# Hand-over from the branches stage to the merge stage: loading and splitting the first chunk of the conv branch output

A Trainium2 kernel in raw Bass, reviewed for correctness before it was run.

## The reference

~~~python
import jax, jax.numpy as jnp
from jax import lax
import numpy as np
D_MODEL = 1024
BATCH = 1
SEQ = 128
DEPTH = 1
DEC_BATCH = 1
DEC_SEQ = 1024
PAST_LEN = 128
GRID_W = 64
CONV_WIDTH = 1024
HGRN_HEADS = 8
HGRN_DK = 128
HGRN_DV = 128
HGRN_KW = HGRN_HEADS * HGRN_DK
HGRN_VW = HGRN_HEADS * HGRN_DV
CHUNK = 32
N_EXPERTS = 16
EC_CAPACITY_FACTOR = 2
D_EXPERT = 1024
EPS = 1e-6
PROJ_WIDTHS = (CONV_WIDTH, CONV_WIDTH, CONV_WIDTH, HGRN_KW, HGRN_KW, HGRN_KW,
               HGRN_VW, HGRN_VW, D_MODEL, D_MODEL)
PROJ_TOTAL = sum(PROJ_WIDTHS)
kernel_name = "hybrid_diffusion_conv_hgrn2_ec_moe_step"
def rmsnorm(x, g):
    xf = x.astype(jnp.float32)
    y = xf * lax.rsqrt(jnp.mean(xf * xf, axis=-1, keepdims=True) + EPS)
    return (y * g.astype(jnp.float32)).astype(x.dtype)
def split_proj(p):
    offs, acc = [], 0
    for w in PROJ_WIDTHS[:-1]:
        acc += w
        offs.append(acc)
    return jnp.split(p, offs, axis=-1)
def short_conv(u, w, b, row_w):
    B, T, Ch = u.shape
    ur = u.reshape(B, T // row_w, row_w, Ch)
    up = jnp.pad(ur, ((0, 0), (0, 0), (1, 1), (0, 0)))
    y = up[:, :, :-2] * w[0] + up[:, :, 1:-1] * w[1] + up[:, :, 2:] * w[2] + b
    return y.reshape(B, T, Ch)
def hgrn2_scan(q, logf, v, s0):
    B, T, H, K = q.shape
    N = T // CHUNK
    k = -jnp.expm1(logf)
    causal = jnp.tril(jnp.ones((CHUNK, CHUNK), dtype=bool))[None, :, :, None, None]
    def to_chunks(a):
        return jnp.moveaxis(a.reshape(B, N, CHUNK, H, a.shape[-1]), 1, 0)
    def step(S, inp):
        qc, lc, kc, vc = inp
        bcum = jnp.cumsum(lc, axis=1)
        o_inter = jnp.einsum('bchk,bhkv->bchv', qc * jnp.exp(bcum), S)
        diff = bcum[:, :, None] - bcum[:, None, :]
        decay = jnp.exp(jnp.where(causal, diff, -jnp.inf))
        attn = jnp.einsum('btshk,bshk->bhts', qc[:, :, None] * decay, kc)
        o_intra = jnp.einsum('bhts,bshv->bthv', attn, vc)
        blast = bcum[:, -1]
        S_new = jnp.exp(blast)[..., None] * S + jnp.einsum(
            'bshk,bshv->bhkv', kc * jnp.exp(blast[:, None] - bcum), vc)
        return S_new, o_inter + o_intra
    S, o = lax.scan(step, s0, (to_chunks(q), to_chunks(logf), to_chunks(k), to_chunks(v)))
    o = jnp.moveaxis(o, 0, 1).reshape(B, T, H, v.shape[-1])
    return o, S
def hgrn2_branch(q_raw, zf, zb, i_raw, g_raw, lb, onorm, s0):
    B, T, _ = q_raw.shape
    f32 = jnp.float32
    q = jax.nn.silu(q_raw.astype(f32)).reshape(B, T, HGRN_HEADS, HGRN_DK)
    v = i_raw.astype(f32).reshape(B, T, HGRN_HEADS, HGRN_DV)
    logf_f = jnp.log(lb[0] + (1.0 - lb[0]) * jax.nn.sigmoid(zf.astype(f32)))
    logf_b = jnp.log(lb[1] + (1.0 - lb[1]) * jax.nn.sigmoid(zb.astype(f32)))
    logf_f = logf_f.reshape(B, T, HGRN_HEADS, HGRN_DK)
    logf_b = logf_b.reshape(B, T, HGRN_HEADS, HGRN_DK)
    s0 = s0.astype(f32)
    o_f, S_f = hgrn2_scan(q, logf_f, v, s0[:, 0])
    o_b, S_b = hgrn2_scan(q[:, ::-1], logf_b[:, ::-1], v[:, ::-1], s0[:, 1])
    o = o_f + o_b[:, ::-1]
    o = o * lax.rsqrt(jnp.mean(o * o, axis=-1, keepdims=True) + EPS)
    o = o * onorm.astype(f32).reshape(HGRN_HEADS, HGRN_DV)
    o = o * jax.nn.silu(g_raw.astype(f32)).reshape(B, T, HGRN_HEADS, HGRN_DV)
    return o.reshape(B, T, HGRN_VW), jnp.stack([S_f, S_b], axis=1)
def expert_choice_ffn(h, w_router, w_g, w_u, w_d):
    B, T, D = h.shape
    cap = EC_CAPACITY_FACTOR * T // N_EXPERTS
    aff = jax.nn.softmax(jnp.einsum('btd,de->bte', h.astype(jnp.float32),
                                    w_router.astype(jnp.float32)), axis=-1)
    top_w, top_idx = lax.top_k(jnp.swapaxes(aff, 1, 2), cap)
    bidx = jnp.arange(B)[:, None, None]
    xs = h[bidx, top_idx]
    hid = jax.nn.silu(jnp.einsum('becd,edf->becf', xs, w_g)) * jnp.einsum('becd,edf->becf', xs, w_u)
    ys = jnp.einsum('becf,efd->becd', hid, w_d) * top_w[..., None].astype(h.dtype)
    return jnp.zeros_like(h).at[bidx, top_idx].add(ys.astype(h.dtype))
def trunk_layer(x, cond, s0, row_w, lb, w_ada, b_ada, norm1, w_in, conv_w, conv_b,
                onorm, w_out_a, w_out_b, w_o, norm2, w_router, w_e_gate, w_e_up, w_e_down):
    D = x.shape[-1]
    mod = (jnp.dot(jax.nn.silu(cond), w_ada) + b_ada).reshape(-1, 1, 6 * D)
    sh1, sc1, g1, sh2, sc2, g2 = jnp.split(mod, 6, axis=-1)
    h = rmsnorm(x, norm1) * (1.0 + sc1) + sh1
    x_in, bg, cg, q, zf, zb, iv, og, ga, gb = split_proj(jnp.dot(h, w_in))
    ya = jnp.dot(bg * short_conv(cg * x_in, conv_w, conv_b, row_w), w_out_a)
    ob, S = hgrn2_branch(q, zf, zb, iv, og, lb, onorm, s0)
    yb = jnp.dot(ob.astype(x.dtype), w_out_b)
    mix = jnp.dot(jax.nn.sigmoid(ga) * ya + jax.nn.sigmoid(gb) * yb, w_o)
    x = x + g1 * mix
    h2 = rmsnorm(x, norm2) * (1.0 + sc2) + sh2
    x = x + g2 * expert_choice_ffn(h2, w_router, w_e_gate, w_e_up, w_e_down)
    return x, S
def setup_inputs(seed: int = 0) -> dict:
    key = jax.random.key(seed)
    ks = jax.random.split(key, 24)
    n = jax.random.normal
    D = D_MODEL
    return {
        'x_prompt': n(ks[0], (BATCH, SEQ, D), jnp.float32),
        'x_sample': n(ks[1], (DEC_BATCH, DEC_SEQ, D), jnp.float32),
        'state_hgrn': 0.5 * n(ks[2], (DEC_BATCH, DEPTH, 2, HGRN_HEADS, HGRN_DK, HGRN_DV), jnp.float32),
        'c': n(ks[3], (DEC_BATCH, D), jnp.float32),
        'c_ctx': n(ks[4], (D,), jnp.float32),
        'w_ada': 0.5 * D ** -0.5 * n(ks[5], (DEPTH, D, 6 * D), jnp.float32),
        'b_ada': 0.02 * n(ks[6], (DEPTH, 6 * D), jnp.float32),
        'norm1': 1.0 + 0.05 * n(ks[7], (DEPTH, D), jnp.float32),
        'w_in': D ** -0.5 * n(ks[8], (DEPTH, D, PROJ_TOTAL), jnp.float32),
        'conv_w': 0.5 * n(ks[9], (DEPTH, 3, CONV_WIDTH), jnp.float32),
        'conv_b': 0.02 * n(ks[10], (DEPTH, CONV_WIDTH), jnp.float32),
        'hgrn_lb': 0.1 * n(ks[11], (2, DEPTH + 1, HGRN_KW), jnp.float32),
        'hgrn_onorm': 1.0 + 0.05 * n(ks[12], (DEPTH, HGRN_VW), jnp.float32),
        'w_out_a': CONV_WIDTH ** -0.5 * n(ks[13], (DEPTH, CONV_WIDTH, D), jnp.float32),
        'w_out_b': HGRN_VW ** -0.5 * n(ks[14], (DEPTH, HGRN_VW, D), jnp.float32),
        'w_o': D ** -0.5 * n(ks[15], (DEPTH, D, D), jnp.float32),
        'norm2': 1.0 + 0.05 * n(ks[16], (DEPTH, D), jnp.float32),
        'w_router': D ** -0.5 * n(ks[17], (DEPTH, D, N_EXPERTS), jnp.float32),
        'w_e_gate': D ** -0.5 * n(ks[18], (DEPTH, N_EXPERTS, D, D_EXPERT), jnp.float32),
        'w_e_up': D ** -0.5 * n(ks[19], (DEPTH, N_EXPERTS, D, D_EXPERT), jnp.float32),
        'w_e_down': D_EXPERT ** -0.5 * n(ks[20], (DEPTH, N_EXPERTS, D_EXPERT, D), jnp.float32),
        'final_norm': 1.0 + 0.05 * n(ks[21], (D,), jnp.float32),
    }
def reference(x_prompt, x_sample, state_hgrn, c, c_ctx, w_ada, b_ada, norm1, w_in, conv_w,
              conv_b, hgrn_lb, hgrn_onorm, w_out_a, w_out_b, w_o, norm2, w_router,
              w_e_gate, w_e_up, w_e_down, final_norm):
    lb_all = jnp.cumsum(jax.nn.softmax(hgrn_lb.astype(jnp.float32), axis=1), axis=1)
    B_p, T_p, _ = x_prompt.shape
    xp = x_prompt
    xs = x_sample
    s_zero = jnp.zeros((B_p, 2, HGRN_HEADS, HGRN_DK, HGRN_DV), jnp.float32)
    ctx_states = []
    for l in range(DEPTH):
        shared = (lb_all[:, l], w_ada[l], b_ada[l], norm1[l], w_in[l], conv_w[l], conv_b[l],
                  hgrn_onorm[l], w_out_a[l], w_out_b[l], w_o[l], norm2[l], w_router[l],
                  w_e_gate[l], w_e_up[l], w_e_down[l])
        xp, S_ctx = trunk_layer(xp, c_ctx, s_zero, T_p, *shared)
        ctx_states.append(S_ctx.astype(x_prompt.dtype))
        xs, _ = trunk_layer(xs, c, state_hgrn[:, l], GRID_W, *shared)
    y_prompt = rmsnorm(xp, final_norm)
    y_sample = rmsnorm(xs, final_norm)
    new_state_hgrn = jnp.stack(ctx_states, axis=1)
    return (y_prompt, y_sample, new_state_hgrn)
_drawn_inputs = setup_inputs
def setup_inputs(seed=0):
    import zlib
    import numpy as np
    out = dict(_drawn_inputs(seed))
    spreads = {}
    factors = {'state_hgrn': 8.0, 'conv_b': 8.0, 'hgrn_onorm': 8.0, 'norm2': 5.164}
    for name, (base, spread) in spreads.items():
        noise = np.random.default_rng([zlib.crc32(name.encode()), seed]).standard_normal(out[name].shape)
        drawn = base * np.exp(spread * noise) if base else spread * noise
        out[name] = __import__('jax').numpy.asarray(drawn.astype(out[name].dtype))
    for name, factor in factors.items():
        out[name] = (out[name] * factor).astype(out[name].dtype)
    return out
~~~

## The kernel before

This version passed the check below.

Parts that the change does not touch are left out, as marked.

~~~python
from contextlib import ExitStack
import numpy as np
import concourse.bass as bass
from concourse import mybir
from concourse.alu_op_type import AluOpType as ALU
ACT = mybir.ActivationFunctionType
AX = mybir.AxisListType
F32 = mybir.dt.float32
F32R = mybir.dt.float32r
U32 = mybir.dt.uint32
BF16 = mybir.dt.bfloat16
ds = bass.ds
P = 128
D = 1024
KT = D // P
TL = 8
TN = TL + 1
CTX = TL
T = TN * P
NCH = 3
CH = T // NCH
ROW = 64
NH = 8
GW = 256
NE = 16
CAP_L = 2 * TL * P // NE
CAP_C = 2 * P // NE
EPS = 1e-6
PARTS = [(0, 0), (1, 0), (0, 1)]
W_SPLIT = 10 * NH
C_ID = 0
C_MK = C_ID + P
C_IOTA = C_MK + 2 * P
C_TOK = C_IOTA + P
C_END = C_TOK + 2 * TN
NCOL = 11
# ... lines 37 to 58 left out
def trunk(nc, x_prompt, x_sample, state, cond, c_ctx, w_ada, b_ada, norm1, w_in, conv_w, conv_b,
# ... lines 60 to 62 left out
    with ctx:
        stage_sems = []
        def lasting(name):
            return nc.alloc_semaphore(name)
        def sem(name):
            stage_sems.append(nc.alloc_semaphore(name))
# ... lines 69 to 73 left out
        def scratch(name, shape):
            return nc.dram_tensor(name, shape, F32, kind="Internal").ap()
        mod_d = scratch("mod_d", [2, 4, D])
        ya_d = scratch("ya_d", [D, T])
        ob_d = scratch("ob_d", [D, T])
        sg_d = scratch("sg_d", [2, D, T])
# ... lines 80 to 82 left out
        PS = [ctx.enter_context(nc.psum_tensor(f"bank{i}", [P, 512], F32)) for i in range(8)]
# ... lines 84 to 86 left out
        CST = keep("CST", [P, C_END])
        IDENT = CST[:, C_ID:C_ID + P]
        A1T = keep("A1T", [P, KT, 2])
        SH1T = keep("SH1T", [P, KT, 2])
        CW = keep("CW", [P, KT, NCOL])
        CT = keep("CT", [P, KT, 2])
        W_OFF = keep.at
        W = keep("W", [P, 5, 2, KT, P], F32R)
        W_FULL = nc.alloc_sbuf_tensor_at("W_FULL", [P, 5, 2, KT, P], F32, offset=W_OFF)
        HT_OFF = keep.at
        HT = keep("HT", [P, 2, KT, T], F32R)
        HT_FULL = nc.alloc_sbuf_tensor_at("HT_FULL", [P, 2, KT, T], F32, offset=HT_OFF)
        after_h = keep.at
        we_in = [lasting(f"we_in{i}") for i in range(8)]
        const_in = lasting("const_in")
        passed = {e: lasting(f"passed_{e}") for e in ("sp", "pool")}
        def settled(eng):
            eng.sem_inc(passed["pool" if eng is nc.gpsimd else "sp"], 1)
        weights_in = [lasting(f"weights_in{i}") for i in range(5)]
        wo_in = lasting("wo_in")
        w_hi = lasting("w_hi")
        w_lo = lasting("w_lo")
        SLOT = KT * GW * 4
        WF = nc.alloc_sbuf_tensor_at("WF", [P, 8, 2, D], F32, offset=W_OFF)
        ORDER_W = [(kind, e, kp) for e in range(-1, NE) for kind in "gdu" for kp in range(4)]
        ORDER_W = [(kind, e + (kind != "d"), kp) for kind, e, kp in ORDER_W]
        ORDER_W = [w for w in ORDER_W if 0 <= w[1] < NE]
        WED_OFF = HT_OFF + KT * T * 4
        WED = nc.alloc_sbuf_tensor_at("WED", [P, 4, KT, GW], F32, offset=WED_OFF)
        pro = Region(nc, after_h, hi)
        early = Region(nc, W_OFF + 3 * 2 * KT * P * 4, HT_OFF)
        CWR = early("CWR", [5, D])
        CR = early("CR", [2, D])
        CE = early("CE", [2, D])
        AW = pro("AW", [P, 4, KT, 512])
        BIX = pro("BIX", [P, 4, P])
        NIX = pro("NIX", [P, 2, P])
        MODX = pro("MODX", [P, 4, P])
        LBI = pro("LBI", [16, 2, P])
        LBM = pro("LBM", [16, P])
        LBO = pro("LBO", [16, 2, P])
        LBS = pro("LBS", [16, P])
        XT = pro("XT", [P, 2, D])
        XJ = pro("XJ", [P, D])
        XN = pro("XN", [P, 2, D])
        XS = pro("XS", [P, TN])
        XR = pro("XR", [P, TN])
# ... lines 134 to 165 left out
        XI, BG, CG, Q, ZF, ZB, IV, OG, GA, GB = (i * D for i in range(10))
        def wload(eng, slot, src, col):
            eng.dma_start(W_FULL[:, slot, 1], src[:, :, ds(col, P)]).then_inc(weights_in[slot], 16)
        def normal_rows(t, half):
            return PS[4 + half + 2 * (t % 2)][:].rearrange("p (k n) -> p k n", k=4), \
                HT_FULL[:, 1, 4 * half:4 * half + 4, t * P:(t + 1) * P]
        def chunk_parts(n):
            lo_, hi_ = n * CH, (n + 1) * CH
# ... lines 174 to 200 left out
        def opening_act(act):
# ... lines 202 to 213 left out
            for t in range(TN + 1):
# ... lines 215 to 226 left out
                if t > 0:
                    src, dst = normal_rows(t - 1, 1)
                    act.wait_ge(xt_t, 2 * t)
                    nc.scalar.activation(dst, src, ACT.Copy).then_inc(xt_act, 1)
            def high(slot):
                act.wait_ge(weights_in[slot], 16)
                nc.scalar.activation(W[:, slot, 0], W_FULL[:, slot, 1], ACT.Copy).then_inc(w_hi, 1)
            high(0)
            act.wait_ge(mod_ct, 1)
            act.sem_inc(gate_read, 6)
            for n in range(NCH):
                cols = slice(n * CH, (n + 1) * CH)
                for k in range(4, KT):
                    for lo_, hi_, c in chunk_parts(n):
                        h = HT_FULL[:, 1, k, lo_:hi_]
                        ins = nc.scalar.activation(h, h, ACT.Identity, bias=SH1T[:, k, c:c + 1],
                                                   scale=A1T[:, k, c:c + 1])
                ins.then_inc(full_act, 1)
                act.wait_ge(full_dve, n + 1)
                nc.scalar.activation(HT[:, 0, 0:4, cols], HT_FULL[:, 1, 0:4, cols], ACT.Copy).then_inc(h_hi, 1)
                act.wait_ge(full_act, n + 1)
                nc.scalar.activation(HT[:, 0, 4:KT, cols], HT_FULL[:, 1, 4:KT, cols], ACT.Copy).then_inc(h_hi, 1)
                if n < 2:
                    high(1 + n)
# ... lines 251 to 293 left out
        def opening_vector(dve):
# ... lines 295 to 323 left out
            for t in range(TN + 1):
# ... lines 325 to 330 left out
                if t > 0:
                    src, dst = normal_rows(t - 1, 0)
                    dve.wait_ge(xt_t, 2 * t - 1)
                    nc.vector.tensor_copy(dst, src).then_inc(xt_dve, 1)
            dve.wait_ge(rows_in, 128)
            dve.wait_ge(ada_mm, 4)
# ... lines 337 to 350 left out
            for n in range(NCH):
# ... lines 352 to 360 left out
                for half in range(2):
                    ks = slice(4 * half, 4 * half + 4)
                    dve.wait_ge(h_hi, 2 * n + half + 1)
                    nc.vector.tensor_tensor(HT[:, 1, ks, cols], HT_FULL[:, 1, ks, cols],
                                            HT[:, 0, ks, cols].bitcast(F32), ALU.subtract).then_inc(h_lo, 1)
                if n < 2:
                    low(1 + n)
# ... lines 368 to 378 left out
        XW = P + 1
        QT = br("QT", [P, T])
        OGT = br("OGT", [P, T])
        KK = br("KK", [P, 2, T])
        X = br("X", [P, 2, TN, XW])
        V = br("V", [P, TN, P])
        SS = br("SS", [P, 2, TL, P])
        SC = br("SC", [P, 2, P])
        RM = br("RM", [P, 3 * XW])
        ZS = br("ZS", [P, 2, CH])
        QR = br("QR", [P, 2, CH])
        VT = br("VT", [P, 2, CH])
        KH = br("KH", [P, 2, 2, 2, P])
        KHT = br("KHT", [P, 2, 4, P])
        G = br("G", [P, 2, 2, 5, 2 * P])
        SM2 = br("SM2", [P, 2, P])
        SM = br("SM", [P, 2, P])
        ON = br("ON", [P, 2, P])
        OB = br("OB", [P, 2, P])
        CU = br("CU", [P, 2, CH])
        CC = br("CC", [P, 2, CH])
        CY = br("CY", [P, 2, CH])
        CWP = br("CWP", [P, NCOL])
        DEC = br("DEC", [P, 2, TN])
        SSQ = br("SSQ", [P, 1])
        RST = br("RST", [P, 1])
        SQJ = br("SQJ", [P, P])
        SGT = QR
        EDGE, NEAR, QUARTER, HALF, BACK = range(5)
        F_STEPS = [(kind, n) for kind in "fwvqo" for n in range(NCH)]
        A_STEPS = [(kind, n) for n in range(NCH) for kind in "xcb"]
        G_STEPS = [(kind, n) for kind in "gh" for n in range(NCH)]
        STEPS = F_STEPS + A_STEPS + G_STEPS
        NS = len(STEPS)
# ... lines 413 to 415 left out
        PAIRS = [(2 * m, min(2, TN - 2 * m)) for m in range((TN + 1) // 2)]
        NP = len(PAIRS)
        FILL = [2, 2, 2, 1, 2, 1, 1, 1, 3]
# ... lines 419 to 493 left out
        def expert_rows(eng, q):
            kind, e, kp = ORDER_W[q]
            src = w_e_v["dgu".index(kind)][:, e, 2 * kp:2 * kp + 2, :]
            eng.dma_start(WF[:, q % 8], src).then_inc(we_in[q % 8], 16)
        def step_no(step):
            return STEPS.index(step)
        def release(eng, g, j):
# ... lines 501 to 506 left out
        SPLITS = [3, 4, 0, 1, 2, 3, 4, 0, 1, 2]
        SPLIT_AT_Z = {1: [0], 3: [1]}
        SPLIT_AT_T = {0: [5], 2: [6], 5: [7], 6: [8], 7: [9]}
# ... lines 510 to 536 left out
        with nc.Block() as block:
            @block.sync
            def _(sp):
                opening_sync(sp)
                def head(g, last):
# ... lines 542 to 546 left out
                    for slot, (last_use, off) in enumerate(
                            ((("f", NCH - 1), XI), (("w", NCH - 1), CG), (("v", NCH - 1), BG),
                             (("q", NCH - 1), GA), (("o", NCH - 1), GB))):
                        sp.wait_ge(product, g * NS + step_no(last_use) + 1)
                        wload(sp, slot, w_in_v, g * P + off)
                    def after(j):
                        kind, n = STEPS[j]
                        if kind == "b":
                            sp.wait_ge(bg_read, g * 3 + n + 1)
                            sp.dma_start(ya_d[ds(g * P, P), n * CH:(n + 1) * CH], CY[:, n % 2]) \
                              .then_inc(ya_out[n % 2], 16)
                        if kind in "gh":
                            i = n + (NCH if kind == "h" else 0)
# ... lines 560 to 562 left out
                        if n == NCH - 1 and kind in "xcbgh":
                            slot = "xcbgh".index(kind)
                            sp.wait_ge(product, g * NS + j + 1)
                            if last and slot < 4:
                                wload(sp, slot, w_oa_v, slot * P)
# ... lines 568 to 585 left out
                    for i in range(2):
                        sp.wait_ge(ya_out[i], g * 16 * (2 - i) + 16 * (2 - i))
                        sp.wait_ge(ob_out[i], g * 16 * (5 - i) + 16 * (5 - i))
                        sp.wait_ge(sg_out[i], g * 48 + 48)
# ... lines 590 to 599 left out
            def _(pe):
                def product_step(g, j):
# ... lines 602 to 613 left out
                    for i, (a, b) in enumerate(PARTS):
                        if first and b == 1:
                            pe.wait_ge(h_lo, 2 * at + 2)
                        for k in range(KT):
                            ins = nc.tensor.matmul(bank[:, 0:CH], W[:, slot, a, k, :],
                                                   HT[:, b, k, at * CH:(at + 1) * CH],
                                                   start=(i == 0 and k == 0), stop=(i == 2 and k == KT - 1))
                    ins.then_inc(product, 1)
                def values_t(g, n):
                    pe.wait_ge(v_read, g * 3 + n + 1)
# ... lines 624 to 650 left out
                def score(g, t):
# ... lines 652 to 656 left out
                    both, back = PS[6 + t % 2][:, 0:P], PS[6 + t % 2][:, P:2 * P]
                    def block_of(out, of, level_k, level_q, ks, qs, size):
                        return nc.tensor.matmul(out[ks:ks + size, qs:qs + size],
                                                of[:, level_k, base + ks:base + ks + size],
# ... lines 661 to 733 left out
            def _(act):
                def high(g, i):
                    slot = SPLITS[i]
                    act.wait_ge(weights_in[slot], g * 32 + 16 * loads_of(slot, i))
                    nc.scalar.activation(W[:, slot, 0], W_FULL[:, slot, 1], ACT.Copy).then_inc(w_hi, 1)
                def sigmoid_z(g, i):
                    b = ZS[:, i % 2]
                    act.wait_ge(product, g * NS + i + 1)
                    if i >= 2:
                        act.wait_ge(k_made, g * 6 + i - 1)
# ... lines 744 to 759 left out
                def values(g, n):
                    act.wait_ge(v_t, g * 3 + n + 1)
                    nc.scalar.activation(V[:, 3 * n:3 * n + 3].rearrange("p t n -> p (t n)"),
                                         PS[2 + n % 2][:, 0:CH], ACT.Copy).then_inc(v_made, 1)
                def keys_exp(g, k):
                    if k == 0:
# ... lines 766 to 773 left out
                def keys(g, k):
# ... lines 775 to 777 left out
                    nc.scalar.activation(KHT[:, k % 2].rearrange("p i n -> p (i n)"), PS[3 - k % 2][:],
                                         ACT.Copy).then_inc(kht_made, 1)
                def level_exp(g, m, d):
                    t0, n = PAIRS[m]
# ... lines 782 to 795 left out
                def sigmoid_qo(g, j):
                    i = j - 9
                    b = QR[:, i % 2]
                    act.wait_ge(product, g * NS + j + 1)
                    if i < 2:
                        act.wait_ge(head_stored, g + 1)
# ... lines 802 to 808 left out
                def sigmoid_gate(g, j):
                    i = j - step_no(("g", 0))
                    b = SGT[:, i % 2]
                    act.wait_ge(product, g * NS + j + 1)
                    if i >= 2:
                        act.wait_ge(sg_out[i % 2], g * 48 + 16 * (i // 2))
# ... lines 815 to 821 left out
                def conv_act(g, j):
                    kind, i = STEPS[j]
                    if kind == "x":
                        act.wait_ge(product, g * NS + j + 1)
                        if i >= 2:
                            act.wait_ge(conv_done, g * 3 + i - 1)
                        nc.scalar.activation(CU[:, i % 2], PS[j % 2][:, 0:CH], ACT.Copy).then_inc(x_read, 1)
                    elif kind == "c":
                        act.wait_ge(cg_read, g * 3 + i + 1)
# ... lines 831 to 901 left out
            def _(dve):
# ... lines 903 to 917 left out
                def value_read(g, n):
                    dve.wait_ge(product, g * NS + 6 + n + 1)
                    if n >= 2:
                        dve.wait_ge(v_t, g * 3 + n - 1)
# ... lines 922 to 939 left out
                def update(g, i):
# ... lines 941 to 952 left out
                    for d in range(2):
                        here = tile_of(s, d)
                        there = here + (1 if d == 0 else -1)
                        ins = nc.vector.scalar_tensor_tensor(
                            SS[:, d, there, :], SS[:, d, here, :], DEC[:, d, here:here + 1],
                            src[:, d * P:(d + 1) * P], ALU.mult, ALU.add)
                    ins.then_inc(state_upd, 1)
                def diffs_back(g, m):
# ... lines 961 to 1011 left out
                def conv_dve(g, j):
# ... lines 1013 to 1015 left out
                    if kind == "c":
                        dve.wait_ge(product, g * NS + j + 1)
                        dve.wait_ge(x_read, g * 3 + i + 1)
                        nc.vector.tensor_tensor(u, u, PS[j % 2][:, 0:CH], ALU.mult).then_inc(cg_read, 1)
                    if kind == "b":
# ... lines 1021 to 1035 left out
                        dve.wait_ge(conv_done, g * 3 + i + 1)
                        dve.wait_ge(product, g * NS + j + 1)
                        if i >= 2:
                            dve.wait_ge(ya_out[0], g * 32 + 16)
                        else:
                            dve.wait_ge(head_stored, g + 1)
# ... lines 1042 to 1045 left out
                opening_vector(dve)
                dve.sem_inc(ob_made, 1)
                dve.wait_ge(x_zero, 2)
                with dve.Fori(0, NH) as g:
                    nc.vector.tensor_scalar(CWP[:].unsqueeze(1), CW[:, ds(g, 1), :], 1.0, None, ALU.mult) \
                      .then_inc(cols_made, 1)
# ... lines 1052 to 1115 left out
            def _(pool):
# ... lines 1117 to 1143 left out
                pool.wait_ge(x_zero, 2)
                with pool.Fori(0, NH) as g:
                    pool.wait_ge(o_t, g * TN + 1)
                    tail_diff(g, 0)
                    tail_diff(g, 1)
                    diffs_ahead(g, 0)
                    tail_diff(g, 2)
                    tail_diff(g, 3)
                    edge_back(g, 0)
                    diffs_ahead(g, 1)
                    edge_back(g, 1)
                    for m in range(2, NP):
                        diffs_ahead(g, m)
                        if m < NP - 1:
                            edge_back(g, m)
        if upto == "branches":
            return
        next_stage()
        MIX = nc.alloc_sbuf_tensor_at("MIX", [P, KT, T], F32, offset=hi - KT * T * 4)
        YO = nc.alloc_sbuf_tensor_at("YO", [P, 2, KT, T], F32R, offset=HT_OFF)
        mg = Region(nc, after_h, hi - KT * T * 4)
        YO_FULL = nc.alloc_sbuf_tensor_at("YO_FULL", [P, 2, KT, T], F32, offset=HT_OFF)
        OBL_FULL = nc.alloc_sbuf_tensor_at("OBL_FULL", [P, KT, T], F32, offset=mg.at)
        OBL = mg("OBL", [P, KT, T], F32R)
        GL = mg("GL", [P, 4, CH])
        MP = mg("MP", [P, 2, CH])
        BI = mg("BI", [P, 16, 64])
        NI = mg("NI", [P, 4, 64])
        AM = nc.alloc_sbuf_tensor_at("AM", [P, KT, GW], F32, offset=W_OFF + 4 * SLOT)
        NB = 2 * KT
        def mod_weights(eng, b):
            eng.dma_start(AM[:], w_ada_v[:, :, 2 * D + b * GW:2 * D + (b + 1) * GW]).then_inc(am_in, 16)
        ch_in = [sem(f"ch_in{i}") for i in range(2 * NCH)]
        ch_hi = sem("ch_hi")
        ch_lo = sem("ch_lo")
        sg_in = [sem(f"sg_in{i}") for i in range(4)]
        sg_used = sem("sg_used")
        m_product = sem("m_product")
        m_part = sem("m_part")
        m_a = sem("m_a")
        m_sum = sem("m_sum")
        am_in = sem("am_in")
        am_mm = sem("am_mm")
        am_row = sem("am_row")
        am_fix = sem("am_fix")
        bi_in = sem("bi_in")
        bi_zero = sem("bi_zero")
        mod_out = sem("mod_out")
        g2_out = sem("g2_out")
        with nc.Block() as block:
            @block.sync
            def _(sp):
                for p, (dst, src) in enumerate(((YO_FULL[:, 1], ya_d), (OBL_FULL[:], ob_d))):
                    for n in range(NCH):
                        cols = slice(n * CH, (n + 1) * CH)
                        sp.dma_start(dst[:, :, cols],
                                     src.rearrange("(k p) t -> p k t", p=P)[:, :, cols]) \
                          .then_inc(ch_in[p * NCH + n], 16)
                    if p == 0:
                        mod_weights(sp, 0)
                sp.wait_ge(bi_zero, 1)
                for j in range(4):
                    sp.dma_start(BI[32 * j:32 * j + 2],
                                 b_ada[0, 2 * D:6 * D].rearrange("(b j i) -> j b i", j=4, i=64)[j]
                                 .partition_broadcast(2)).then_inc(bi_in, 16)
                    sp.dma_start(NI[32 * j:32 * j + 2],
                                 norm2[0].rearrange("(b j i) -> j b i", j=4, i=64)[j]
                                 .partition_broadcast(2)).then_inc(bi_in, 16)
                for b in range(4, NB):
                    sp.wait_ge(am_mm, b - 3)
                    mod_weights(sp, b - 3)
                    sp.wait_ge(m_product, (b - 3) * NCH)
                    wload(sp, b % 4, w_oa_v if b < KT else w_ob_v, (b % KT) * P)
                    if b == KT + 3:
                        for slot in range(4):
                            sp.dma_start(WED[:, slot], w_o_v[:, :, slot * GW:(slot + 1) * GW]).then_inc(wo_in, 16)
                for b in range(NB - 3, NB):
                    sp.wait_ge(am_mm, b)
                    mod_weights(sp, b)
            @block.gpsimd
            def _(pool):
                with pool.Fori(0, NB // 4) as s:
                    for j in range(4 * NCH):
                        m, n = j // NCH, j % NCH
                        pool.wait_ge(sg_used, s * 4 * NCH + j + 1)
                        settled(pool)
                        pool.dma_start(GL[:, j % 4], sg_flat[ds(s * 4 * P + m * P, P), n * CH:(n + 1) * CH]) \
                            .then_inc(sg_in[j % 4], 16)
            @block.tensor
            def _(pe):
# ... lines 1234 to 1238 left out
                        for j in range(4):
                            ins = nc.tensor.matmul(PS[4 + b % 2][32 * j:32 * j + 2, 0:64], CT[:, k, :],
                                                   AM[:, k, 64 * j:64 * j + 64],
                                                   start=(k == 0), stop=(k == KT - 1))
                    ins.then_inc(am_mm, 1)
                for p in range(2):
                    for s in range(2):
                        for m in range(4):
                            for n in range(NCH):
                                j = m * NCH + n
                                step = s * 4 * NCH + (p * KT * NCH + j)
                                if n == 0:
                                    pe.wait_ge(w_lo, s * 4 + (W_SPLIT + p * KT + m + 1))
                                if m == 0:
                                    pe.wait_ge(ch_hi, p * NCH + n + 1)
                                pe.wait_ge(sg_used, step + 1)
                                for i, (a, b) in enumerate(PARTS):
                                    src = OBL[:] if (p, b) == (1, 1) else YO[:, b]
                                    if m == 0 and b == 1:
                                        pe.wait_ge(ch_lo, p * NCH + n + 1)
                                    for k in range(KT):
                                        ins = nc.tensor.matmul(PS[j % 4][:, 0:CH], W[:, m, a, k, :],
                                                               src[:, k, n * CH:(n + 1) * CH],
                                                               start=(i == 0 and k == 0),
                                                               stop=(i == 2 and k == KT - 1))
                                ins.then_inc(m_product, 1)
                                if n == 0:
                                    mod_rows(p * KT + 4 * s + m)
            @block.scalar
            def _(act):
                def chunk(i):
                    cols = slice(i % NCH * CH, (i % NCH + 1) * CH)
                    src = YO_FULL[:, 1] if i < NCH else OBL_FULL[:]
                    act.wait_ge(ch_in[i], 16)
                    if i >= NCH:
                        act.wait_ge(m_product, (KT - 1) * NCH + (i - NCH) + 1)
                    nc.scalar.activation(YO[:, 0, :, cols], src[:, :, cols], ACT.Copy).then_inc(ch_hi, 1)
                def mod_store(act, v):
                    if v == 2:
                        act.wait_ge(am_fix, 1)
                    else:
                        act.wait_ge(am_row, 4 * v + 4)
                    for j in range(4):
                        act.dma_start(mod_d[:, v, :].rearrange("c (b j i) -> j c b i", j=4, i=64)[j],
                                      BI[32 * j:32 * j + 2, 4 * v:4 * v + 4]).then_inc(g2_out if v == 3 else mod_out, 16)
                for i in range(NCH):
                    chunk(i)
                for b in range(3, NB):
                    act.wait_ge(weights_in[b % 4], 16 * (2 * NH + 1 + b // 4))
                    nc.scalar.activation(W[:, b % 4, 0], W_FULL[:, b % 4, 1], ACT.Copy).then_inc(w_hi, 1)
                    if b == KT + 2:
                        for i in range(NCH, 2 * NCH):
                            chunk(i)
                    if b in (7, 11):
                        mod_store(act, b // 4 - 1)
                for v in (2, 3):
                    mod_store(act, v)
                act.wait_ge(mod_out, 192)
                act.wait_ge(g2_out, 64)
            @block.vector
            def _(dve):
                def chunk(i):
                    cols = slice(i % NCH * CH, (i % NCH + 1) * CH)
                    if i < NCH:
                        dst, full = YO[:, 1, :, cols], YO_FULL[:, 1, :, cols]
                    else:
                        dst, full = OBL[:, :, cols], OBL_FULL[:, :, cols]
                    dve.wait_ge(ch_hi, i + 1)
                    nc.vector.tensor_tensor(dst, full, YO[:, 0, :, cols].bitcast(F32),
                                            ALU.subtract).then_inc(ch_lo, 1)
                def gate(s, p, m, n):
                    j = m * NCH + n
                    step = s * 4 * NCH + (p * KT * NCH + j)
                    out = MIX[:, 4 * s + m:4 * s + m + 1, n * CH:(n + 1) * CH]
                    dve.wait_ge(m_product, step + 1)
                    dve.wait_ge(sg_in[j % 4], s * 48 + (p * 96 + 16 * (j // 4) + 16))
                    if p == 0:
                        ins = nc.vector.tensor_tensor(out, PS[j % 4][:, 0:CH].unsqueeze(1),
                                                      GL[:, j % 4].unsqueeze(1), ALU.mult)
                        ins.then_inc(sg_used, 1)
                    else:
                        part = MP[:, j % 2]
                        nc.vector.tensor_tensor(part, PS[j % 4][:, 0:CH], GL[:, j % 4], ALU.mult) \
                          .then_inc(sg_used, 1)
                        dve.wait_ge(sg_used, step + 5)
                        nc.vector.tensor_tensor(out, out, part.unsqueeze(1), ALU.add).then_inc(m_sum, 1)
                def low(s, b):
                    dve.wait_ge(w_hi, s * 4 + (W_SPLIT + b + 1))
                    nc.vector.tensor_tensor(W[:, b % 4, 1], W_FULL[:, b % 4, 1],
                                            W[:, b % 4, 0].bitcast(F32), ALU.subtract).then_inc(w_lo, 1)
                def mod_rows(b):
                    if b == 0:
                        dve.wait_ge(bi_in, 128)
                    dve.wait_ge(am_mm, b + 1)
                    nc.vector.tensor_tensor(BI[0:98, b], PS[4 + b % 2][0:98, 0:64], BI[0:98, b],
                                            ALU.add).then_inc(am_row, 1)
                    if b == 11:
                        dve.wait_ge(am_row, 12)
                        nc.vector.scalar_tensor_tensor(BI[0:98, 8:12], BI[0:98, 8:12], 1.0, NI[0:98],
                                                       ALU.add, ALU.mult).then_inc(am_fix, 1)
                nc.vector.memset(BI[:], 0.0)
                nc.vector.memset(NI[:], 0.0).then_inc(bi_zero, 1)
                dve.sem_inc(sg_used, 4)
                for i in range(NCH):
                    chunk(i)
                for s in range(2):
                    for m in range(4):
                        low(s, m + 3)
                        for n in range(NCH):
                            gate(s, 0, m, n)
                            if n == 0:
                                mod_rows(4 * s + m)
                for i in range(NCH, 2 * NCH):
                    chunk(i)
                dve.wait_ge(sg_used, 4 + KT * NCH)
                for s in range(2):
                    for m in range(4):
                        if KT + 4 * s + m + 3 < NB:
                            low(s, KT + m + 3)
# ... lines 1358 to 1363 left out
        TB = mx("TB", [P, TN, NE + 1, 5], BF16)
        POST = mx("POST", [P, TN, NE + 1])
        after_tables = mx.at
        TA = mx("TA", [P, TN, NE + 1])
        H2T = mx("H2T", [P, KT, P])
        AFT = mx("AFT", [NE, T])
        WR = mx("WR", [P, KT, NE])
        WOH = nc.alloc_sbuf_tensor_at("WOH", [P, 4, KT, GW], F32R, offset=W_OFF + 4 * SLOT)
        WOL = nc.alloc_sbuf_tensor_at("WOL", [P, 4, KT, GW], F32R, offset=WED_OFF)
        MIXL = nc.alloc_sbuf_tensor_at("MIXL", [P, KT, T], F32R, offset=hi - KT * T * 4)
# ... lines 1374 to 1378 left out
        XL = mx("XL", [P, 2, D])
        X1 = mx("X1", [P, 2, D])
        H2 = mx("H2", [P, 2, D])
        MH_FULL = nc.alloc_sbuf_tensor_at("MH_FULL", [P, 2, D], F32, offset=mx.at)
        MH = mx("MH", [P, 2, KT, P], F32R)
        RS2 = mx("RS2", [P, 2, TN])
        SMX = mx("SMX", [P, 3, TN])
        LEX = mx("LEX", [P, 2, NE])
        sl = Region(nc, hi - KT * T * 4, hi)
        WK = sl("WK", [NE, T])
        SEL = sl("SEL", [NE, T])
        CUM = sl("CUM", [NE, T])
        M8 = sl("M8", [NE, 2, 8])
        TR = sl("TR", [P, TN, NE + 1])
# ... lines 1393 to 1425 left out
        ORDER = list(range(TN))
        with nc.Block() as block:
# ... lines 1428 to 1543 left out
            def _(act):
                def mix_high(i):
                    t = ORDER[i]
                    if i >= 2:
                        act.wait_ge(n2_sq, i - 1)
                    nc.scalar.activation(MH[:, i % 2], MIX[:, :, t * P:(t + 1) * P], ACT.Copy).then_inc(mix_hi, 1)
                act.wait_ge(wo_in, 64)
                mix_high(0)
                for slot in range(4):
                    nc.scalar.activation(WOH[:, slot], WED[:, slot], ACT.Copy).then_inc(wo_hi, 1)
                mix_high(1)
                for i in range(TN + 1):
# ... lines 1556 to 1577 left out
                    if i < TN:
                        if i:
                            act.wait_ge(logits, i)
                        for h in range(2):
                            act.wait_ge(h2_t, 2 * i + h + 1)
                            nc.scalar.activation(H2T[:, 4 * h:4 * h + 4, :].rearrange("p k n -> p (k n)"),
                                                 PS[4 + h][:], ACT.Copy).then_inc(h2_sb, 1)
            @block.vector
            def _(dve):
# ... lines 1587 to 1674 left out
        NX = CAP_L + CAP_C
        ex = Region(nc, after_tables, hi)
        CX = ex("CX", [P, P + 1])
        G2 = ex("G2", [P, D])
        G2C = ex("G2C", [P, GW])
        OH = ex("OH", [P, TN, P], BF16)
        IDX = ex("IDX", [P, 3, NE], U32)
        TW = ex("TW", [P, 2, NE])
        TOK4 = ex("TOK4", [P, 1])
        XG = ex("XG", [P, D])
        XC = ex("XC", [P, GW])
        XH = ex("XH", [P, 2, KT, CAP_L], F32R)
        XL2 = ex("XL2", [P, 2, KT, CAP_L], F32R)
        XCT = ex("XCT", [P, 2, 2, P])
        SG = ex("SG", [P, D])
        SGC = ex("SGC", [P, GW])
        HH = ex("HH", [P, KT, CAP_L], F32R)
        HL = ex("HL", [P, KT, CAP_L], F32R)
        HC = ex("HC", [P, 2, P])
        YS = ex("YS", [P, D])
        YC = ex("YC", [P, GW])
        NR_ = 5
        WH = ex("WH", [P, NR_, 2, D], F32R)
        WL = ex("WL", [P, NR_, 2, D], F32R)
        h2_quarters = h2_d.rearrange("t (a n) -> (t a) n", a=4)
        FN = ex("FN", [P, D])
        OHT = ex("OHT", [P, TN, P])
        TOKF = ex("TOKF", [P, 2])
# ... lines 1703 to 1741 left out
        LAST = NE - 1
        NQ = len(ORDER_W)
        LEAD = 3
# ... lines 1745 to 1751 left out
        with nc.Block() as block:
# ... lines 1753 to 1907 left out
            def _(act):
                def high(q):
                    act.wait_ge(we_in[q % 8], 16 * (q // 8 + 1))
                    if q >= NR_:
                        act.wait_ge(used, q - NR_ + 1)
                    nc.scalar.activation(WH[:, q % NR_], WF[:, q % 8], ACT.Copy).then_inc(h_made, 1)
                def rows_high(e):
                    for h in range(2):
# ... lines 1916 to 1918 left out
                        nc.scalar.activation(XH[:, e % 2, 4 * h:4 * h + 4], PS[h][:].rearrange("p (k n) -> p k n", k=4),
                                             ACT.Copy).then_inc(xh_made, 1)
                def hidden_high(e):
                    if e:
                        done(act, "d", e - 1)
                    for h in range(2):
                        act.wait_ge(hid_t, 3 * e + h + 1)
                        nc.scalar.activation(HH[:, 4 * h:4 * h + 4], PS[2 + h][:].rearrange("p (k n) -> p k n", k=4),
                                             ACT.Copy).then_inc(hh_made, 1)
                    act.wait_ge(hid_t, 3 * e + 3)
                    nc.scalar.activation(HC[:], PS[7][:, 0:GW].rearrange("p (c n) -> p c n", c=2),
                                         ACT.Copy).then_inc(hh_made, 1)
                def sigmoid(e):
                    done(act, "g", e)
# ... lines 1933 to 1935 left out
                    for b, src in parts:
                        nc.scalar.activation(b, src, ACT.Exp, scale=-1.0).then_inc(g_exp, 1)
                    for i, b in enumerate((SG[:], SGC[:])):
                        act.wait_ge(g_exp, 3 * e + i + 2)
# ... lines 1940 to 1973 left out
            def _(dve):
# ... lines 1975 to 2009 left out
                def hidden(e):
                    done(dve, "u", e)
                    dve.wait_ge(g_silu, 3 * e + 3)
                    for b, src in ((SG[:, 0:512], PS[2][:]), (SG[:, 512:D], PS[3][:]), (SGC[:], PS[7][:, 0:GW])):
                        nc.vector.tensor_tensor(b, b, src, ALU.mult).then_inc(hid, 1)
                def hidden_low(e):
                    for h in range(2):
# ... lines 2017 to 2019 left out
                def silu(e):
                    for i, (b, src) in enumerate(((SG[:, 0:512], PS[0][:]), (SG[:, 512:D], PS[1][:]),
                                                  (SGC[:], PS[6][:, 0:GW]))):
                        dve.wait_ge(g_sig, 2 * e + (2 if i == 2 else 1))
                        nc.vector.tensor_tensor(b, b, src, ALU.mult).then_inc(g_silu, 1)
                def results(e):
                    done(dve, "d", e)
# ... lines 2027 to 2100 left out
_INS = ['x_prompt', 'x_sample', 'state_hgrn', 'c', 'c_ctx', 'w_ada', 'b_ada', 'norm1', 'w_in', 'conv_w', 'conv_b',
        'hgrn_lb', 'hgrn_onorm', 'w_out_a', 'w_out_b', 'w_o', 'norm2', 'w_router', 'w_e_gate', 'w_e_up',
        'w_e_down', 'final_norm']
_OUTS = [((1, P, D), 'float32'), ((1, TL * P, D), 'float32'), ((1, 1, 2, D // P, P, P), 'float32')]
def kernel(**inputs):
# ... lines 2106 to 2112 left out
    args = [nc.dram_tensor(name, a.shape, _mybir.dt.from_np(a.dtype), kind="ExternalInput").ap()
            for name, a in arrays.items()]
    for i, (shape, dtype) in enumerate(_OUTS):
        dt = _mybir.dt.from_np(_np.dtype(dtype))
        args.append(nc.dram_tensor(f"out_{i}_dram", shape, dt, kind="ExternalOutput").ap())
# ... lines 2118 to 2121 left out
~~~

## The change

The merge stage used to begin by waiting for the first third of `ya_d` to come back from DRAM. The new version has the pool queue fetch that chunk at the end of the branches stage, once the last projection has finished with `HT`, so the transfer overlaps the tail of that stage. In the merge stage the rounding of chunk 0 into its high part is shared, with ScalarE taking the first four k-tiles and VectorE the last four. The memsets of `BI` and `NI` move behind chunk 0 so that the first matmul can start sooner.

~~~diff
--- before.py
+++ after.py
@@ -103,8 +103,9 @@
         def settled(eng):
             eng.sem_inc(passed["pool" if eng is nc.gpsimd else "sp"], 1)
         weights_in = [lasting(f"weights_in{i}") for i in range(5)]
         wo_in = lasting("wo_in")
+        ya_in = lasting("ya_in")
         w_hi = lasting("w_hi")
         w_lo = lasting("w_lo")
         SLOT = KT * GW * 4
         WF = nc.alloc_sbuf_tensor_at("WF", [P, 8, 2, D], F32, offset=W_OFF)
@@ -1155,8 +1156,13 @@
                     for m in range(2, NP):
                         diffs_ahead(g, m)
                         if m < NP - 1:
                             edge_back(g, m)
+                pool.wait_ge(product, NH * NS)
+                for i in range(2):
+                    pool.wait_ge(ya_out[i], NH * 16 * (2 - i))
+                pool.dma_start(HT_FULL[:, 1, :, 0:CH], ya_d.rearrange("(k p) t -> p k t", p=P)[:, :, 0:CH]) \
+                    .then_inc(ya_in, 16)
         if upto == "branches":
             return
         next_stage()
         MIX = nc.alloc_sbuf_tensor_at("MIX", [P, KT, T], F32, offset=hi - KT * T * 4)
@@ -1172,9 +1178,10 @@
         AM = nc.alloc_sbuf_tensor_at("AM", [P, KT, GW], F32, offset=W_OFF + 4 * SLOT)
         NB = 2 * KT
         def mod_weights(eng, b):
             eng.dma_start(AM[:], w_ada_v[:, :, 2 * D + b * GW:2 * D + (b + 1) * GW]).then_inc(am_in, 16)
-        ch_in = [sem(f"ch_in{i}") for i in range(2 * NCH)]
+        ch_in = [ya_in] + [sem(f"ch_in{i}") for i in range(1, 2 * NCH)]
+        ch_hi0 = sem("ch_hi0")
         ch_hi = sem("ch_hi")
         ch_lo = sem("ch_lo")
         sg_in = [sem(f"sg_in{i}") for i in range(4)]
         sg_used = sem("sg_used")
@@ -1193,15 +1200,15 @@
         with nc.Block() as block:
             @block.sync
             def _(sp):
                 for p, (dst, src) in enumerate(((YO_FULL[:, 1], ya_d), (OBL_FULL[:], ob_d))):
-                    for n in range(NCH):
+                    for n in range(1 - p, NCH):
                         cols = slice(n * CH, (n + 1) * CH)
                         sp.dma_start(dst[:, :, cols],
                                      src.rearrange("(k p) t -> p k t", p=P)[:, :, cols]) \
                           .then_inc(ch_in[p * NCH + n], 16)
-                    if p == 0:
-                        mod_weights(sp, 0)
+                        if p == 0 and n == 1:
+                            mod_weights(sp, 0)
                 sp.wait_ge(bi_zero, 1)
                 for j in range(4):
                     sp.dma_start(BI[32 * j:32 * j + 2],
                                  b_ada[0, 2 * D:6 * D].rearrange("(b j i) -> j b i", j=4, i=64)[j]
@@ -1250,8 +1257,10 @@
                                 if n == 0:
                                     pe.wait_ge(w_lo, s * 4 + (W_SPLIT + p * KT + m + 1))
                                 if m == 0:
                                     pe.wait_ge(ch_hi, p * NCH + n + 1)
+                                if step == 0:
+                                    pe.wait_ge(ch_hi0, 1)
                                 pe.wait_ge(sg_used, step + 1)
                                 for i, (a, b) in enumerate(PARTS):
                                     src = OBL[:] if (p, b) == (1, 1) else YO[:, b]
                                     if m == 0 and b == 1:
@@ -1271,9 +1280,10 @@
                     src = YO_FULL[:, 1] if i < NCH else OBL_FULL[:]
                     act.wait_ge(ch_in[i], 16)
                     if i >= NCH:
                         act.wait_ge(m_product, (KT - 1) * NCH + (i - NCH) + 1)
-                    nc.scalar.activation(YO[:, 0, :, cols], src[:, :, cols], ACT.Copy).then_inc(ch_hi, 1)
+                    ks = slice(0, KT if i else KT // 2)
+                    nc.scalar.activation(YO[:, 0, ks, cols], src[:, ks, cols], ACT.Copy).then_inc(ch_hi, 1)
                 def mod_store(act, v):
                     if v == 2:
                         act.wait_ge(am_fix, 1)
                     else:
@@ -1302,8 +1312,12 @@
                     if i < NCH:
                         dst, full = YO[:, 1, :, cols], YO_FULL[:, 1, :, cols]
                     else:
                         dst, full = OBL[:, :, cols], OBL_FULL[:, :, cols]
+                    if i == 0:
+                        dve.wait_ge(ch_in[0], 16)
+                        nc.vector.tensor_copy(YO[:, 0, KT // 2:KT, cols], full[:, KT // 2:KT]).then_inc(ch_hi0, 1)
+                        dve.wait_ge(ch_hi0, 1)
                     dve.wait_ge(ch_hi, i + 1)
                     nc.vector.tensor_tensor(dst, full, YO[:, 0, :, cols].bitcast(F32),
                                             ALU.subtract).then_inc(ch_lo, 1)
                 def gate(s, p, m, n):
@@ -1335,12 +1349,13 @@
                     if b == 11:
                         dve.wait_ge(am_row, 12)
                         nc.vector.scalar_tensor_tensor(BI[0:98, 8:12], BI[0:98, 8:12], 1.0, NI[0:98],
                                                        ALU.add, ALU.mult).then_inc(am_fix, 1)
+                dve.sem_inc(sg_used, 4)
+                chunk(0)
                 nc.vector.memset(BI[:], 0.0)
                 nc.vector.memset(NI[:], 0.0).then_inc(bi_zero, 1)
-                dve.sem_inc(sg_used, 4)
-                for i in range(NCH):
+                for i in range(1, NCH):
                     chunk(i)
                 for s in range(2):
                     for m in range(4):
                         low(s, m + 3)
~~~

## The check

The check is the build for the chip, then a run in the instruction-level simulator with its race detector on. The run must end, and the outputs must be finite and agree with the reference within bounds. The ways it can end:

A. it passes
B. a data race: two accesses to the same memory (SBUF, PSUM or DRAM) that nothing orders, a PSUM bank conflict among them
C. a semaphore race: a wait that different increments can meet, or an increment or clear that is not ordered with a wait and can change what the wait sees
D. deadlock or hang: instructions wait on each other for ever, whether the build finds the cycle, the simulator stops, or the run times out
E. NaN or inf turns up in an output or on the way
F. wrong values: finite, but they differ from the reference by more than the check allows
G. a read of memory that was never written or still holds another tile's data, or an access out of bounds
H. the build refuses the kernel: no space, an operand or instruction that the hardware rules do not allow, or a check of the builder such as low-precision accumulation
I. the chip stops the program with an error

## The review, before the run

**Early write into HT (highest risk).** The pool DMA fills `HT_FULL[:, 1, :, 0:CH]`, which holds the low part of h, while other engines are still in the branches block.
- The late readers are the product matmuls, whose operand is `HT[:, b, k, ...]`. Each step ends in `ins.then_inc(product, 1)`.
- NS is 15 + 9 + 6 = 30, so `pool.wait_ge(product, NH * NS)` waits for 240. That is the value the last step of head 7 reaches (7·30 + 30), so every matmul read has retired.
- The opening's ScalarE and VectorE accesses to `HT[:, 1]` precede `h_lo`. PE waits on that with `2 * at + 2`, so the order reaches pool through PE.
- The visible branch buffers sit in `br`, not in HT.

**DRAM read of ya_d.** Per head, chunks 0 and 2 add 32 to `ya_out[0]` and chunk 1 adds 16 to `ya_out[1]`. Over eight heads that makes 256 and 128, exactly `NH * 16 * (2 - i)`. Both waits ask for the full total, so no mixture of partial DMA completions can satisfy them early.

**Progress.** The new waits follow pool's `Fori`, so all pool work for the other engines is already issued. No engine's section in that block waits for the new DMA.

**In flight across the barrier.** `ya_in` is `lasting`, so it is not in `stage_sems`. `weights_in` already crosses this boundary in the same way. It receives one increment of 16, and both consumers wait for 16: ScalarE's `act.wait_ge(ch_in[i], 16)` and VectorE's `dve.wait_ge(ch_in[0], 16)`. `YO_FULL` has the offset and shape of `HT_FULL`, so the bytes line up. The other SP loads write disjoint columns.

**SP loop.** `range(1 - p, NCH)` gives n = 1, 2 for p = 0 and n = 0, 1, 2 for p = 1. That covers `ch_in[1..5]` once each. `mod_weights(sp, 0)` runs once, at n = 1.

**Split of chunk 0.**
- ScalarE writes `YO[:, 0, 0:4]` and VectorE writes `YO[:, 0, 4:8]`, so the two are disjoint.
- The in-place subtract overwrites `YO[:, 1]` only after `ch_hi0 >= 1` and `ch_hi >= 1`, so both reads of the source and both writes of the high part have finished. The wait on its own copy covers the same-engine read-after-write, which the Trainium skill's VectorE page says is not safe without a semaphore.
- PE waits for `ch_hi` and, at `step == 0`, for `ch_hi0`. Later steps inherit this in program order.
- `ch_hi` still totals 6, so its other thresholds hold.

**Reuse later.** ScalarE's chunk 3 overwrites `YO[:, 0]` in these columns after `m_product >= 22`. Step 21 is the last p = 0 use of n = 0, and PE had waited for `ch_hi0` before it. `WED` overlays `HT[:, 1]` but is loaded only after `m_product >= 24`.

**VectorE reordering.** Chunk 0 needs only `ya_in` and ScalarE's first copy. SP issues all its ya and ob loads before `bi_zero`, so the delayed memsets close no cycle. `mod_rows(0)` still waits for `bi_in` at 128, and those DMAs follow `bi_zero`. `sg_used` still starts with 4.

**Numerics and build.** The second half's high part now comes from a VectorE `tensor_copy` from F32 to F32R instead of a ScalarE Copy. The low part is the difference from the value actually stored, so the split stays consistent if the engine rounds on output as it does for the existing F32R subtracts. The slices are [P, 4, 384] on both sides. Stage semaphores are unchanged in number, and one lasting semaphore is added.

The place that deserves the least trust is the pool DMA, which replaces a full barrier with three waits. The merge loop's pool DMA uses `settled(pool)` and this one does not, but SP's static DMAs do without it too. The counts close.

Chances: A 87%, B 4%, C 2%, D 1%, E 1%, F 2%, G 1%, H 2%, I 0%.

Forecast: A

## The result

The version read memory that it had not written, or went out of bounds.

~~~text
RuntimeError: Attempt to read data for sbuf tensor YO_FULL_10515 (id: 61) accessed memory that's potentially conflicting with
  - HT_FULL_57 (line 98, 
~~~

## The repair

A later version passed the same check. Against the failing version:

~~~diff
--- before.py
+++ after.py
@@ -1271,19 +1271,19 @@
                                                                start=(i == 0 and k == 0),
                                                                stop=(i == 2 and k == KT - 1))
                                 ins.then_inc(m_product, 1)
                                 if n == 0:
                                     mod_rows(p * KT + 4 * s + m)
             @block.scalar
             def _(act):
                 def chunk(i):
                     cols = slice(i % NCH * CH, (i % NCH + 1) * CH)
-                    src = YO_FULL[:, 1] if i < NCH else OBL_FULL[:]
+                    src = HT_FULL[:, 1] if i == 0 else YO_FULL[:, 1] if i < NCH else OBL_FULL[:]
                     act.wait_ge(ch_in[i], 16)
                     if i >= NCH:
                         act.wait_ge(m_product, (KT - 1) * NCH + (i - NCH) + 1)
                     ks = slice(0, KT if i else KT // 2)
                     nc.scalar.activation(YO[:, 0, ks, cols], src[:, ks, cols], ACT.Copy).then_inc(ch_hi, 1)
                 def mod_store(act, v):
                     if v == 2:
                         act.wait_ge(am_fix, 1)
                     else:
@@ -1308,18 +1308,19 @@
             @block.vector
             def _(dve):
                 def chunk(i):
                     cols = slice(i % NCH * CH, (i % NCH + 1) * CH)
                     if i < NCH:
                         dst, full = YO[:, 1, :, cols], YO_FULL[:, 1, :, cols]
                     else:
                         dst, full = OBL[:, :, cols], OBL_FULL[:, :, cols]
                     if i == 0:
+                        full = HT_FULL[:, 1, :, cols]
                         dve.wait_ge(ch_in[0], 16)
                         nc.vector.tensor_copy(YO[:, 0, KT // 2:KT, cols], full[:, KT // 2:KT]).then_inc(ch_hi0, 1)
                         dve.wait_ge(ch_hi0, 1)
                     dve.wait_ge(ch_hi, i + 1)
                     nc.vector.tensor_tensor(dst, full, YO[:, 0, :, cols].bitcast(F32),
                                             ALU.subtract).then_inc(ch_lo, 1)
                 def gate(s, p, m, n):
                     j = m * NCH + n
                     step = s * 4 * NCH + (p * KT * NCH + j)
~~~

## Which parts matter

Each of these was run through the same check:

- only the part of the repair at lines 1280 to 1280 (from `src = YO_FULL[:, 1] if i < NCH else OBL_FULL[:]`) of the failing version: read memory that it had not written, or went out of bounds, as before
- only the part of the repair at lines 1317 to 1317 (from `dve.wait_ge(ch_in[0], 16)`) of the failing version: read memory that it had not written, or went out of bounds, as before

## Why

**The fault.** Chunk 0 is written under one tensor name and read under another.
- The changed pool block loads it with `pool.dma_start(HT_FULL[:, 1, :, 0:CH], ...)`.
- The merge stage allocates a second tensor over the same bytes: `YO_FULL = nc.alloc_sbuf_tensor_at("YO_FULL", [P, 2, KT, T], F32, offset=HT_OFF)`.
- ScalarE's `chunk(0)` takes `src = YO_FULL[:, 1]`. VectorE's `chunk(0)` takes `full = YO_FULL[:, 1, :, cols]` for its `tensor_copy` and its subtract.

The simulator tracks which tensor last wrote each SBUF byte and refuses a read such as these, by ScalarE's copy or by VectorE's `tensor_copy` or subtract, through a different tensor. The message gives both names: a read for `YO_FULL_10515` that conflicts with `HT_FULL_57 (line 98, `. Counted out in the listing, line 98 is the allocation of `HT_FULL`.

**Order of events.**
1. Pool waits for `product` and `ya_out`, then starts the DMA. Its bytes now belong to `HT_FULL`.
2. The merge block starts. SP loads only chunks 1 and 2 under `YO_FULL`, because of `for n in range(1 - p, NCH)`. Nothing writes chunk 0 under that name.
3. `ya_in` reaches 16. ScalarE passes `act.wait_ge(ch_in[i], 16)`, VectorE passes `dve.wait_ge(ch_in[0], 16)`, and one of them reads chunk 0 as `YO_FULL`. The read is refused.

Before the change, SP wrote all three chunks through `YO_FULL[:, 1]`, so each read used its writer's name.

**Why no other alias trips.** The printed code reads data under the name that wrote it.
- `wload` writes `W_FULL` and `high` reads `W_FULL`; the subtract then writes `W`, and the matmul reads `W`.
- High parts are read back as `HT[:, 0, ks, cols].bitcast(F32)` and `YO[:, 0, :, cols].bitcast(F32)`, although an F32 tensor covers the same bytes in each case.

The new DMA is the one transfer in the change that crosses names.

**The repair.** Both of its edits are needed.
- ScalarE's source becomes `HT_FULL[:, 1] if i == 0 else ...`. With this alone the check failed as before, since VectorE still reads `YO_FULL`.
- VectorE gains `full = HT_FULL[:, 1, :, cols]` for chunk 0. With this alone the check failed as before, since ScalarE still reads `YO_FULL`.

Together they put all three reads of chunk 0 under the writer's name. The in-place subtract then writes the low part as `YO`, and the matmul reads it as `YO`. The repaired version allocates `YO_FULL` over the bytes just the same and passes, so allocation alone does not trigger the refusal.

The repair changes no wait, DMA, address or shape. `HT_FULL` and `YO_FULL` share offset, shape and dtype, so the same bytes are read at the same point in the order. It meets the checker's rule rather than curing a wrong access. The pool waits, the SP loop bounds, the split of the high part and the move of the memsets stay as the change made them, and pass.

**Not settled.** Which engine's read was refused first is not shown. The message is cut off after its first entry, and the messages of the two partial runs are not printed.

## On a chip

The naming fault itself should do no harm on a chip: both tensors are placed at `HT_OFF` with the same shape and dtype, and both readers wait for the DMA's full increment of 16. This rests on the code; no chip run is shown.

## The review in hindsight

The step that went wrong is "`YO_FULL` has the offset and shape of `HT_FULL`, so the bytes line up." The address claim is correct, but it was taken as enough. It was not asked whether the simulator allows bytes written as `HT_FULL` to be read as `YO_FULL`.

The printed code held a sign of that rule. High parts are read as `YO[:, 0, :, cols].bitcast(F32)` and `HT[:, 0, ks, cols].bitcast(F32)`, although `YO_FULL` and `HT_FULL` already give an F32 view of those bytes. `W` and `W_FULL` follow the same habit. Listing, for chunk 0, the tensor name of the last write and of each read would have given `HT_FULL` against `YO_FULL` three times.

The least trust went to the pool DMA, which is the right instruction, but over its ordering and `settled(pool)` rather than its destination's name. The work on `product`, `ya_out`, `ch_hi`, `ch_hi0` and the SP loop stands: the repair leaves all of it alone and the result passes.

## What to carry to other kernels

When a load moves across a stage boundary where the same bytes get a new tensor name, list for each byte range the name that last wrote it and the name of every later read. In a simulator that tracks ownership, equal offset, shape and dtype do not make two tensors interchangeable. Follow every reader on every engine: here renaming the ScalarE read alone, or the VectorE reads alone, still failed the check, and the version that renamed both passed.
